# A change to a kernel

A Trainium2 kernel in raw Bass. Each change is traced through the code before it is run; then its result is given, and at the end why.

## The inputs

From the reference program:

~~~python
D_MODEL = 1024
BATCH = 1
SEQ = 256
DEPTH = 2
DEC_BATCH = 8
DEC_SEQ = 16
PAST_LEN = 512
CHUNK = 64
Q_BLOCK = 128
HEAD_DIM = 64
H_SB = 6
H_FOX = 6
H_DSA = 6
MIX_W = 6 * 64
IDX_HEADS = 4
IDX_DIM = 64
TOPK_MAX = 256
N_BRANCH = 3
D_FF = 2816
ROPE_THETA = 10000.0
EPS = 1e-6
FFN_RES = 0.5
N_MOD = 9
N_NORM = 6
SPLIT_SIZES = (3 * MIX_W, 3 * MIX_W, H_FOX, 3 * MIX_W, IDX_HEADS * IDX_DIM, IDX_DIM, IDX_HEADS, N_BRANCH * D_MODEL)
N_IN = 9 * MIX_W + H_FOX + IDX_HEADS * IDX_DIM + IDX_DIM + IDX_HEADS + N_BRANCH * D_MODEL
kernel_name = 'hybrid_streaming_sb_fox_dsa_step'
_drawn_inputs = setup_inputs
def setup_inputs(seed: int = 0) -> dict:
    key = jax.random.key(seed)
    ks = jax.random.split(key, 21)
    def nrm(k, shape):
        return jax.random.normal(k, shape, dtype=jnp.float32)
    kv_sb = (DEPTH, DEC_BATCH, PAST_LEN, H_SB, HEAD_DIM)
    kv_fox = (DEPTH, DEC_BATCH, PAST_LEN, H_FOX, HEAD_DIM)
    kv_dsa = (DEPTH, DEC_BATCH, PAST_LEN, H_DSA, HEAD_DIM)
    return {
        'x_prompt': nrm(ks[0], (BATCH, SEQ, D_MODEL)),
        'x_sample': nrm(ks[1], (DEC_BATCH, DEC_SEQ, D_MODEL)),
        'cache_sb_k': nrm(ks[2], kv_sb),
        'cache_sb_v': nrm(ks[3], kv_sb),
        'cache_fox_k': nrm(ks[4], kv_fox),
        'cache_fox_v': nrm(ks[5], kv_fox),
        'cache_fox_logf': jax.nn.log_sigmoid(1.0 + 0.5 * nrm(ks[6], (DEPTH, DEC_BATCH, PAST_LEN, H_FOX))),
        'cache_dsa_k': nrm(ks[7], kv_dsa),
        'cache_dsa_v': nrm(ks[8], kv_dsa),
        'cache_dsa_kidx': nrm(ks[9], (DEPTH, DEC_BATCH, PAST_LEN, IDX_DIM)),
        'c_prompt': nrm(ks[10], (BATCH, D_MODEL)),
        'c_sample': nrm(ks[11], (DEC_BATCH, D_MODEL)),
        'norm_g': 1.0 + 0.05 * nrm(ks[12], (DEPTH, N_NORM, D_MODEL)),
        'w_ada': nrm(ks[13], (DEPTH, D_MODEL, N_MOD * D_MODEL)) * (0.5 * D_MODEL ** -0.5),
        'b_ada': 0.02 * nrm(ks[14], (DEPTH, N_MOD * D_MODEL)),
        'ffn_w_in': nrm(ks[15], (DEPTH, 2, D_MODEL, 2 * D_FF)) * D_MODEL ** -0.5,
        'ffn_w_out': nrm(ks[16], (DEPTH, 2, D_FF, D_MODEL)) * D_FF ** -0.5,
        'w_in': nrm(ks[17], (DEPTH, D_MODEL, N_IN)) * D_MODEL ** -0.5,
        'b_forget': 1.0 + 0.1 * nrm(ks[18], (DEPTH, H_FOX)),
        'w_branch': nrm(ks[19], (DEPTH, N_BRANCH, MIX_W, D_MODEL)) * MIX_W ** -0.5,
        'w_out': nrm(ks[20], (DEPTH, D_MODEL, D_MODEL)) * D_MODEL ** -0.5,
    }
def setup_inputs(seed=0):
    import zlib
    import numpy as np
    out = dict(_drawn_inputs(seed))
    spreads = {}
    factors = {}
    for name, (base, spread) in spreads.items():
        noise = np.random.default_rng([zlib.crc32(name.encode()), seed]).standard_normal(out[name].shape)
        drawn = base * np.exp(spread * noise) if base else spread * noise
        out[name] = __import__('jax').numpy.asarray(drawn.astype(out[name].dtype))
    for name, factor in factors.items():
        out[name] = (out[name] * factor).astype(out[name].dtype)
    return out
~~~

## The kernel

This version passes the check below. Parts that the changes do not touch are left out, as marked.

~~~python
import concourse.bass as bass
from concourse import mybir
from contextlib import ExitStack, contextmanager
ALU = mybir.AluOpType
ACT = mybir.ActivationFunctionType
AXX = mybir.AxisListType.X
F32 = mybir.dt.float32
P = 128
D = 1024
KD = D // P
NPROMPT = 256
NB = 8
NT = 16
NSAMPLE = NB * NT
T = NPROMPT + NSAMPLE
TT = T // P
DEPTH = 2
PAST = 512
KEYS = PAST + NT
PC = PAST // P
NH = 6
HD = 64
NPAIR = NH // 2
MIX = NH * HD
NBR = 3
SB, FOX, DSA = range(NBR)
IH = 4
FF = 2816
NFF = FF // P
NC = 9
NMOD = 9
EPS = 1e-6
SCALE = HD ** -0.5
TOPK_P = NPROMPT // 4
TOPK_S = KEYS // 4
NEG = -1e30
TAKEN = -3e38
COL_QKV = [0, 3 * MIX, 6 * MIX + NH]
COL_F = 6 * MIX
COL_IDX = 9 * MIX + NH
NIDX = IH * HD + HD + IH
COL_GATE = COL_IDX + NIDX
GATE_FIRST = [0, 1, 2]
GATE_INDEX = [3, 4, 5]
# ... lines 45 to 53 stand in the diff
N_ADA, N_ADA_FIRST = 18, 4
PAIRS = NFF
PLAIN, AHEAD = 2, 2
PLAIN_BANK = (4, 1)
SEVENS = PAIRS - PLAIN
KF = NFF // 2
SLAB = [(0, 6), (6, 5)]
SEVEN_OUT = 3
ADA_PAIR = {(0, 0): (4, 7, 10, 13, 16, 19), (0, 1): (5, 9, 13, 17), (1, 0): (4, 7, 10, 13, 16, 19), (1, 1): ()}
ADA_BASE = {(0, 0): N_ADA_FIRST, (0, 1): N_ADA, (1, 0): N_ADA + N_ADA_FIRST, (1, 1): 2 * N_ADA}
ADA_TILE, ADA_UNIT = (4, 8), range(6)
N_ADA_PROJ = len(ADA_TILE) + len(ADA_UNIT)
COEF_NORM, COEF_GAIN = (1, 2, 3, 4, 5, 6), (2, 3, 3, 5, 6, 6)
R_IN = [0, 0]
R_OUT = [R_IN[0] + N_IN - 1, 0]
R_PROJ = R_OUT[0] + N_OUT
R_GATE = R_PROJ + N_PROJ
R_BRANCH = R_GATE + N_GATE - 1
R_WOUT = R_BRANCH + N_BRANCH
R_IN[1] = R_WOUT + N_WOUT
R_OUT[1] = R_IN[1] + N_IN - 1
RINGS = R_OUT[1] + N_OUT
PROJ = [6, 7, 9, 8, 0, 1, 2, 3, 4, 5]
PLAIN_PROJ = 3
SEVEN_PROJ = N_PROJ - PLAIN_PROJ
PROJ_ORDER = [(0, 0), (1, 0), (0, 1), (0, 2), (1, 1), (1, 2), (2, 0), (2, 1), (2, 2)]
PTILES = len(PROJ_ORDER)
HALF = T // 2
GROUP = [slice(0, HALF), slice(HALF, T)]
PROMPT_PART = [slice(0, HALF), slice(HALF, NPROMPT)]
UNIT = 4
NU = NB * NPAIR // UNIT
NSTEP = NU * NBR
NCACHE = NB * NBR
KBUF, VBUF = 3, 4
def unit_groups(s):
    return [(s // NU * NB + g // NPAIR, g % NPAIR) for g in range(s % NU * UNIT, s % NU * UNIT + UNIT)]
def unit_spans(s):
    out, i = [], 0
    while i < UNIT:
        n, a = unit_groups(s)[i]
        k = min(NPAIR - a, UNIT - i)
        out.append((i, i + k, n % NB, a))
        i += k
    return out
def last_part(s):
    before = [u for u in GATE_UNIT if u < s]
    return GATE_UNIT[max(before)] if before else None
def last_unit(n):
    return divmod(NPAIR * n + NPAIR - 1, UNIT)
assert TOPK_P % 8 == 0 and TOPK_S // 8 == 2 * NB
def program(nc, t):
    with ExitStack() as ctx:
        def sb(name, width):
            return ctx.enter_context(nc.sbuf_tensor(name, [P, width], F32))
        def sem(name):
            return ctx.enter_context(nc.semaphore(name))
        X = sb("X", KD * T)[:, :].rearrange("p (k t) -> p k t", k=KD)
        HR = sb("H", KD * T)
        H = HR[:, :].rearrange("p (k t) -> p k t", k=KD)
        BIG = sb("BIG", 24 * T)
        QR = sb("QR", 12960)
        RING = sb("RING", 2 * 4096)
        QKTR = sb("QKT", NBR * 2 * NPAIR * NPROMPT)
        QKT = QKTR[:, :].rearrange("p (r i a t) -> p r i a t", r=NBR, i=2, a=NPAIR)
        QBLKR = sb("QBLK", NBR * NPAIR * NB * 32)
        QBLK = QBLKR[:, :].rearrange(
            "p (r a b c) -> p r a b c", r=NBR, a=NPAIR, b=NB)
        OTR = sb("OT", NBR * NPAIR * T)
        OT = OTR[:, :].rearrange("p (g t) -> p g t", t=T)
        MOD = [sb(f"MOD{l}", NMOD * KD * NC)[:, :].rearrange("p (m c) -> p m c", c=NC) for l in range(DEPTH)]
        BG = [sb(f"BG{l}", 120) for l in range(DEPTH)]
        MASKR = sb("MASKS", 3 * 2 * NPROMPT)
# ... lines 127 to 208 left out
        KC = QKTR[:, 0:KBUF * PC * MIX].rearrange("p (s c w) -> p s c w", s=KBUF, c=PC)
# ... lines 210 to 224 left out
        PS = ctx.enter_context(nc.psum_tensor("PS", [P, 8, 512], F32))
# ... lines 226 to 228 left out
        def sems(name):
            return [sem(f"{name}_{g}") for g in "ab"]
# ... lines 231 to 268 left out
        k_full = [sem(f"k_full{i}") for i in range(KBUF)]
# ... lines 270 to 272 left out
        kt_ready, kt_free = sem("kt_ready"), sem("kt_free")
# ... lines 274 to 304 left out
        def _(sp):
# ... lines 306 to 400 left out
                    sp.wait_ge(y_ready[1], b * KD + KD)
                load_in(l, f, 2)
            load_first_in(0, 0)
            sp.dma_start(MASKS, t["k_masks"]).then_inc(in_k, 16)
            sp.dma_start(ROPE, t["k_rope"]).then_inc(in_k, 16)
            sp.dma_start(OWN[:, :], t["k_own"]).then_inc(in_k, 16)
            sp.dma_start(MSB[:, :], t["k_msb"]).then_inc(in_k, 16)
            sp.dma_start(MFOX[:, :], t["k_mfox"]).then_inc(in_k, 16)
            for l in range(DEPTH):
                sp.dma_start(BF[:, l * NH:(l + 1) * NH], t["b_forget"][l:l + 1, :].to_broadcast([P, NH])).then_inc(in_k, 16)
            for l in range(DEPTH):
                first_two_in(l, 0)
                swiglu_weights(l, 0)
                w = t["w_in"][l].rearrange("(k p) n -> p k n", p=P)
                for i in range(N_PROJ):
                    r = R_PROJ + i
                    if i == 0:
                        sp.wait_ge(half_used, l * 8 + 4)
                    elif i == 1:
                        sp.wait_ge(y_ready[1], 3 * l * KD + KD)
                    elif i <= 4:
                        sp.wait_ge(p_ready, l * PTILES + (4, 6, 9)[i - 2])
                    else:
                        sp.wait_ge(p2_ready, l * SEVEN_PROJ + i - 4)
                    kind = PROJ[i]
                    if kind < 9:
                        load(l, r, by_k(l, r, w, COL_QKV[kind // 3] + (kind % 3) * MIX, MIX))
                    else:
                        d = ring(l, r, KD, NIDX + NH)
                        load(l, r, [(d[:, :, 0:NIDX], w[:, :, COL_IDX:COL_IDX + NIDX]),
                                    (d[:, :, NIDX:NIDX + NH], w[:, :, COL_F:COL_F + NH])])
                    if i in (1, 2):
                        proj_ada(l, i - 1)
                    elif i >= 4:
                        proj_ada(l, i - 2)
                    if i == 4:
                        for c in range(PC):
                            sp.dma_start(LFC[:, c * 48:c * 48 + 48].rearrange("p (b h) -> p b h", b=NB),
                                         t["cache_fox_logf"][l][:, c * P:c * P + P, :].rearrange("b p h -> p b h")).then_inc(gc_full, 16)
                        for c in range(PC):
                            sp.dma_start(KIC[:, c, :].rearrange("p (b d) -> p b d", b=NB),
                                         t["cache_dsa_kidx"][l][:, c * P:c * P + P, :].rearrange("b p d -> p b d")).then_inc(ki_full, 16)
                    if i == 7:
                        sp.wait_ge(nf_stored, l * 16 + 16)
                        for b in range(NB):
                            sp.dma_start(GS[b * NH:(b + 1) * NH, PAST:KEYS],
                                         t["o_fox_logf_s"][l, b].rearrange("t h -> h t"),
                                         allow_slow_non_contiguous=True).then_inc(gn_full, 16)
                    if i == 9:
                        sp.wait_ge(g_ready, l * 2 + 2)
                        sp.dma_start(g_p, RSTD[0:NH, 0:NPROMPT]).then_inc(g_stored, 16)
                        sp.dma_start(g_s.rearrange("(g t) k -> g t k", t=NT),
                                     GX[0:48, :][:, None, :].to_broadcast([48, NT, KEYS])).then_inc(gs_stored, 16)
                def gates(g):
                    r = R_GATE + g - 1
                    if g <= 2:
                        sp.wait_ge(p2_ready, l * SEVEN_PROJ + SEVEN_PROJ - 2 + g)
                    else:
                        sp.wait_ge(gate_ready, l * 24 + 3 * (g - 1))
                    load(l, r, by_k(l, r, w, COL_GATE + g * MIX, MIX))
                for g in range(1, 4):
                    gates(g)
                sp.wait_ge(g_stored, l * 16 + 16)
                sp.wait_ge(gs_stored, l * 16 + 16)
                sp.wait_ge(is_done, l + 1)
                sp.dma_start(GB, g_p.rearrange("(o h) k -> o h k", o=1).to_broadcast([P, NH, NPROMPT])).then_inc(gb_full, 16)
                gates(4)
                gates(5)
                sp.wait_ge(stored, l * 208 + 208)
                settle(sp)
                sp.wait_ge(s_ready, l * 6 + 6)
                settle(sp)
                def load_keys(n):
# ... lines 474 to 481 stand in the diff
                for n in range(KBUF):
                    load_keys(n)
                gates(6)
                for s in range(-2, NSTEP):
                    for n in range(KBUF, NCACHE):
                        if last_unit(n - KBUF)[0] == s + 2:
                            load_keys(n)
                    if s == -1:
                        gates(7)
                    if s == max(ROUND_S):
                        sp.wait_ge(msk_ready, l * 3 + 3)
                        for b in range(NB):
                            sp.dma_start(m_s[b * NH * NT:(b + 1) * NH * NT, :].rearrange("(h t) k -> t h k", t=NT),
                                         WKS[b * NT:(b + 1) * NT, :][:, None, :].to_broadcast([NT, NH, KEYS])).then_inc(msk_stored, 16)
                w = t["w_branch"][l].rearrange("n (k p) d -> p (n k) d", p=P)
                for i in range(N_BRANCH):
                    r = R_BRANCH + i
                    if i < 2:
                        sp.wait_ge(gate_ready, l * 24 + 21 + 3 * i)
                        sp.wait_ge(msk_stored, (l + 1) * NB * 16)
                    else:
                        sp.wait_ge(br_ready, l * 24 + 6 * (i - 1))
                    load(l, r, by_k(l, r, w, i * 256, 256, k=9))
                w = t["w_out"][l].rearrange("(k p) n -> p k n", p=P)
                for i in range(N_WOUT):
                    r = R_WOUT + i
                    sp.wait_ge(br_ready, l * 24 + 18 + 6 * i)
                    load(l, r, by_k(l, r, w, i * 512, 512))
                load_first_in(l, 1)
                if l + 1 < DEPTH:
                    sp.dma_start(MASKS, t["k_masks"]).then_inc(in_k, 16)
                first_two_in(l, 1)
                swiglu_weights(l, 1)
        @block.tensor
        def _(pe):
            def full(l, r):
                n = l * RINGS + r
                pe.wait_ge(slot_full[n % 2], 32 * (n // 2 + 1))
            pe.wait_ge(in_x, 32)
            pe.wait_ge(in_id, 16)
            for g in range(6):
                pe.wait_ge(xt_free, g + 1)
                for j in range(4):
                    k, tt = 4 * (g % 2) + j, g // 2
                    mm = pe.transpose(PS[:, g % 2, j * P:(j + 1) * P],
                                      qr(tt * 1024 + k * P, P), IDENT[:, :])
                mm.then_inc(xt_ready, 1)
            pe.wait_ge(c_ready, 1)
            for k in range(KD):
                mm = pe.transpose(PS[:, 2, k * NC:(k + 1) * NC], BIG[0:NC, 3 * D + k * P:3 * D + (k + 1) * P], IDENT[0:NC, 0:NC])
            mm.then_inc(ct_ready, 1)
            pe.wait_ge(c_silu, 1)
            def sums(q, g):
                for k in range(KD):
                    j = k % 4
                    pe.wait_ge(sq_ready[g], 8 * q + k + 1)
                    mm = pe.matmul(PS[32 * j:32 * j + 32, 6 + g, 0:HALF], ONES[:, :], SQ[:, k, GROUP[g]], start=(k < 4), stop=(k >= 4))
                mm.then_inc(sums_ready[g], 1)
            def mean(q, g):
                pe.wait_ge(sums_copied[g], q + 1)
                pe.matmul(PS[:, 6 + g, 0:HALF], MEAN[:, :], VAR[:, GROUP[g]], start=True, stop=True).then_inc(ms_ready[g], 1)
            def ada_unit(w, bank=6, col=0):
                for k in range(KD):
                    for j in range(4):
                        mm = pe.matmul(PS[32 * j:32 * j + 32, bank, col:col + P], CT[:, k, :], w[:, k, j * P:(j + 1) * P],
                                       start=(k == 0), stop=(k == KD - 1))
                mm.then_inc(acc_ready, 1)
            def ada_turned(a, bank=7):
                pe.wait_ge(ar_ready, a + 1)
                pe.wait_ge(mod_free, a + 1)
                pe.transpose(PS[:, bank, 0:P], AR[:, :], IDENT[:, :]).then_inc(mod_ready, 1)
            def ada_in_turn(a):
                pe.wait_ge(ada_full, 32 * (a - N_ADA_FIRST + 1))
# ... lines 555 to 746 left out
            for l in range(DEPTH):
# ... lines 748 to 903 left out
                    mm.then_inc(is_ready, 1)
                def prompt_scores(it):
                    r, qt = it // 2, it % 2
                    if it:
                        pe.wait_ge(z_taken, l * 6 + it)
                    for h in range(NH):
                        s = slice(64 * (h % 2), 64 * (h % 2) + 64)
                        mm = pe.matmul(PS[:, 2 * (h % 2) + h // 4, (h // 2 % 2) * 256:(h // 2 % 2) * 256 + 256],
                                       QKT[s, r, 0, h // 2, qt * P:(qt + 1) * P], QKT[s, r, 1, h // 2, :],
                                       start=True, stop=True)
                    mm.then_inc(s_ready, 1)
                pe.wait_ge(it_free, l * 8 + 10)
                for h in range(IH):
                    if h >= 2:
                        pe.wait_ge(relu_ready, l * 6 + 1)
                        gate_tile(GATE_SCORE[h - 2], h - 2, 0)
                        pe.wait_ge(relu_ready, l * 6 + (h + 1))
                    for half in range(2):
                        for bp in range(4):
                            mm = pe.matmul(PS[32 * bp:32 * bp + 32, 4 + 2 * (h % 2) + half, 0:264], QIP[:, h, bp, :],
                                           KIT[:, bp, half * 264:(half + 1) * 264], start=True, stop=True)
                    mm.then_inc(is_ready, 1)
                pe.wait_ge(gate_taken, l * 24 + GATE_SCORE[-1] + 1)
                prompt_scores(0)
                pe.wait_ge(relu_ready, l * 6 + 5)
                gate_tile(GATE_PROMPT[0][0], 4, 0)
                prompt_scores(1)
                pe.wait_ge(relu_ready, l * 6 + 6)
                for i, n in enumerate(GATE_PROMPT[0][1:]):
                    gate_tile(n, 4 + i, (n, 0)[i])
                pe.wait_ge(gate_taken, l * 24 + GATE_PROMPT[0][-1] + 1)
                for it in range(6):
                    r = it // 2
                    pe.wait_ge(p_done, l * 6 + (it + 1))
                    for g in range(3):
                        n = 3 * it + g
                        if n >= 2:
                            pe.wait_ge(pt_copied, l * 18 + (n - 1))
                        for j in range(4):
                            mm = pe.transpose(PS[:, 5 + n % 2, j * P:(j + 1) * P],
                                              EP[:, 2 * g + j // 2, (j % 2) * P:(j % 2 + 1) * P], IDENT[:, :])
                        mm.then_inc(pt_ready, 1)
                    if it + 2 < 6:
                        prompt_scores(it + 2)
                    if it:
                        pe.wait_ge(po_copied, l * 6 + it)
                    pe.wait_ge(pt_copied, l * 18 + (3 * it + 3))
                    for h in range(NH):
                        for kt in range(2):
                            mm = pe.matmul(PS[64 * (h % 2):64 * (h % 2) + 64, 7, (h // 2) * P:(h // 2 + 1) * P],
                                           VT[:, r, kt, h * HD:(h + 1) * HD],
                                           PTP[:, (h % 2) * NPAIR + h // 2, kt, :],
                                           start=(kt == 0), stop=(kt == 1))
                    mm.then_inc(pv_out, 1)
                    if it == 4:
                        pe.wait_ge(gate_taken, l * 24 + GATE_PROMPT[4][0] + 1)
                    if it + 1 < 6:
                        for i, n in enumerate(GATE_PROMPT[it + 1]):
                            gate_tile(n, 4 + i, GATE_PROMPT[it][-1] + 1)
                        if len(GATE_PROMPT[it + 1]) > 1:
                            pe.wait_ge(gate_taken, l * 24 + GATE_PROMPT[it + 1][-1] + 1)
                pe.wait_ge(po_copied, l * 6 + 6)
                def turn_group(s, i, bank):
                    n, a = unit_groups(s)[i]
                    pe.wait_ge(k_full[n % KBUF], l * (NCACHE // KBUF * 16) + 16 * (n // KBUF + 1))
                    for c in range(PC):
                        mm = pe.transpose(PS[:, bank, c * P:(c + 1) * P], KC[:, n % KBUF, c, a * P:(a + 1) * P], IDENT[:, :])
                    return mm
                def part_copied(s):
                    if last_part(s):
                        n, half = last_part(s)
                        if half:
                            pe.wait_ge(gate_taken, l * 24 + n + 1)
# ... lines 977 to 984 stand in the diff
                    for i in range(3):
                        mm = turn_group(s, i, i)
                    mm.then_inc(kt_ready, 1)
                def gate_part(s):
                    n, half = GATE_UNIT[s]
                    r = R_GATE + n // 3 - 1
                    if half == 0 and n % 3 == 0:
# ... lines 992 to 998 stand in the diff
                                       start=(k == 0), stop=(k == KD - 1))
                    mm.then_inc(gate_ready if half else half_ready, 1)
                def scores(s):
                    pe.wait_ge(kt_free, 3 * (l * NSTEP + s) + 4)
                    if l or s:
                        pe.wait_ge(sz_taken, l * NSTEP + s)
                    if s >= 2:
                        pe.wait_ge(sn_copied, l * NSTEP + s - 1)
                    for half in range(2):
                        for i, (n, a) in enumerate(unit_groups(s)):
                            mm = pe.matmul(PS[32 * i:32 * i + 32, 4 + half, 0:264], QBLK[:, n // NB, a, n % NB, :],
                                           KT[s % 2][:, i, half * 264:(half + 1) * 264], start=True, stop=True)
                    mm.then_inc(ss_ready, 1)
                def values(s):
                    for n in sorted({n for n, _ in unit_groups(s)}):
                        pe.wait_ge(v_full[n % VBUF], l * (NCACHE // VBUF * 32) + 32 * (n // VBUF + 1))
                    pe.wait_ge(ou_ready, l * NSTEP + s + 1)
                    if l or s:
                        pe.wait_ge(o_free, l * NSTEP + s)
                    pe.wait_ge(st_copied, l * NSTEP + s + 1)
                    pe.wait_ge(sn_copied, l * NSTEP + s + 1)
                    for c in range(PC + 1):
                        k = P if c < PC else NT
                        for i, (n, a) in enumerate(unit_groups(s)):
                            v = VC[n % VBUF][:, c, a * P:(a + 1) * P] if c < PC else VN[n % VBUF][0:NT, a * P:(a + 1) * P]
                            mm = pe.matmul(PS[32 * i:32 * i + 32, 7, 0:P], PTS[0:k, c, i * 32:(i + 1) * 32], v,
                                           start=(c == 0), stop=(c == PC))
                    mm.then_inc(pv_ready, 1)
                def output(s):
                    pe.wait_ge(ou_ready, l * NSTEP + s + 2)
                    settle(pe)
                    pe.matmul(PS[:, 7, P:P + UNIT * NT], OU[s % 2], OWN_ROW, start=True, stop=True).then_inc(o_ready, 1)
                def turn_probs(s):
                    if s < NU:
                        pe.wait_ge(ps_ready, l * NU + s + 1)
                    else:
                        pe.wait_ge(es_ready, l * NSTEP + s + 1)
                    if s:
                        pe.wait_ge(st_copied, l * NSTEP + s)
                    for c in range(PC):
                        mm = pe.transpose(PS[:, 6, c * P:(c + 1) * P], ES[s % 2][:, c * P:(c + 1) * P], IDENT[:, :])
                    mm.then_inc(st_ready, 1)
                def turn_new_probs(s):
                    if s + 1 < NSTEP:
                        pe.wait_ge(sz_taken, l * NSTEP + s + 2)
                    pe.transpose(PS[0:NT, 4, 3 * P:4 * P], ES[s % 2][:, PAST:KEYS], IDENT[:, :]).then_inc(st_ready, 1)
                def step(s):
                    if s < NSTEP:
                        scores(s)
                    if 2 <= s:
                        values(s - 2)
                    if s >= 3:
                        output(s - 3)
# ... lines 1052 to 1067 stand in the diff
                output(NSTEP - 1)
                pe.wait_ge(o_free, l * NSTEP + NSTEP + 1)
                for i in range(N_BRANCH):
                    full(l, R_BRANCH + i)
                    w = ring(l, R_BRANCH + i, 9, 256)
                    for m in range(2):
                        for n in range(NBR):
                            pe.wait_ge(br_free, l * 24 + (6 * i + 3 * m + n + 1))
                            for k in range(NPAIR):
                                mm = pe.matmul(PS[:, n, 0:T], w[:, 3 * n + k, m * P:(m + 1) * P], OT[:, 3 * n + k, :],
                                               start=(k == 0), stop=(k == NPAIR - 1))
                            mm.then_inc(br_ready, 1)
                b = 3 * l + 1
                pe.wait_ge(br_free, l * 24 + 27)
                for m in range(KD):
                    r = R_WOUT + m // 4
                    if m % 4 == 0:
                        full(l, r)
                    w = ring(l, r, KD, 512)
                    pe.wait_ge(y_free[0], 8 * b + m + 1)
                    for k in range(KD):
                        if m == 0:
                            pe.wait_ge(mg_ready, l * 8 + k + 1)
                        mm = pe.matmul(PS[:, m % 2, 0:HALF], w[:, k, (m % 4) * P:(m % 4 + 1) * P], MG[:, k, GROUP[0]],
                                       start=(k == 0), stop=(k == KD - 1))
                    mm.then_inc(y_ready[0], 1)
                for m in range(KD):
                    w = ring(l, R_WOUT + m // 4, KD, 512)
                    if m >= 4:
                        pe.wait_ge(y_free[1], 8 * b + m - 1)
                    for k in range(KD):
                        mm = pe.matmul(PS[:, 2 + (m + 2) % 4, 0:HALF], w[:, k, (m % 4) * P:(m % 4 + 1) * P], MG[:, k, GROUP[1]],
                                       start=(k == 0), stop=(k == KD - 1))
                        if m == 0 and k == 4:
                            sums(2 * b + 1, 0)
                        if m == 1 and k == 2:
                            mean(2 * b + 1, 0)
                        if m == 4 and k == 2:
                            sums(2 * b + 2, 0)
                        if m == 5 and k == 0:
                            mean(2 * b + 2, 0)
                    mm.then_inc(y_ready[1], 1)
                swiglu_in(l, 1)
                swiglu_out(l, 1)
            def turned_out(tt):
                for g in range(2):
                    n = 2 * tt + g
                    pe.wait_ge(xt_free, 6 + n + 1)
                    for j in range(4):
                        k = 4 * g + j
                        mm = pe.transpose(PS[:, g, j * P:(j + 1) * P], X[:, k, tt * P:(tt + 1) * P], IDENT[:, :])
                    mm.then_inc(xt_ready, 1)
            pe.wait_ge(y_free[0], 8 * 5 + 10)
            pe.wait_ge(x_ready[0], 56)
            turned_out(0)
            sums(11, 1)
            mean(11, 1)
            pe.wait_ge(x_ready[1], 56)
            turned_out(1)
            turned_out(2)
        @block.scalar
        def _(act):
            begin, link = chained(act, ach)
            A = nc.scalar.activation
            act.wait_ge(in_c, 32)
            A(BIG[0:NC, D:2 * D], BIG[0:NC, 0:D], ACT.Sigmoid).then_inc(c_act, 1)
            for g in range(6):
                act.wait_ge(xt_ready, g + 1)
                ins = A(X[:, 4 * (g % 2):4 * (g % 2) + 4, (g // 2) * P:(g // 2 + 1) * P],
                        PS[:, g % 2, :].rearrange("p (k t) -> p k t", k=4), ACT.Copy)
                ins.then_inc(xt_free, 1)
            act.wait_ge(xt_free, 2 + 6)
            act.sem_inc(x_turned, 1)
# ... lines 1141 to 1227 left out
            for l in range(DEPTH):
# ... lines 1229 to 1345 left out
                    begin()
                    link(A(QIT[:, :, tt * P:(tt + 1) * P], PS[:, 5 + tt, 0:2 * P].rearrange("p (a t) -> p a t", a=2), ACT.Copy))
                    A(KITP[:, tt * P:(tt + 1) * P], PS[:, 5 + tt, 2 * P:3 * P], ACT.Copy).then_inc(it_free, 1)
                take_gate(GATE_INDEX[1], 1)
                act.wait_ge(it_ready, l * 8 + 3)
                begin()
                for par in range(2):
                    s = slice(64 * par, 64 * par + 64)
                    for h in range(IH):
                        dst = QIP[s, h, :, NT * par:NT * par + NT]
                        src = PS[s, 5, h * P:(h + 1) * P].rearrange("p (i z t) -> p i z t", z=2, t=NT)[:, :, par, :]
                        ins = A(dst, src, ACT.Copy)
                        if par == 0 or h < IH - 1:
                            link(ins)
                ins.then_inc(it_free, 1)
                act.wait_ge(it_ready, l * 8 + 4)
                begin()
                src = PS[:, 6, 0:P].rearrange("p (i z t) -> p i z t", z=2, t=NT)
                link(A(KIT[0:64, :, PAST:KEYS], src[0:64, :, 0, :], ACT.Copy))
                A(KIT[64:128, :, PAST:KEYS], src[64:128, :, 1, :], ACT.Copy).then_inc(it_free, 1)
                take_gate(GATE_INDEX[2], 2)
                for bp in range(4):
                    act.wait_ge(it_ready, l * 8 + (5 + bp))
                    A(KIT[:, bp, 0:PAST], PS[:, 5 + bp % 2, :], ACT.Copy).then_inc(it_free, 1)
                act.wait_ge(g_stored, l * 16 + 16)
                act.wait_ge(gs_stored, l * 16 + 16)
                for n in range(6):
                    act.wait_ge(is_ready, l * 6 + (n + 1))
                    act.wait_ge(relu_free, l * 6 + (n + 1))
                    if n < 2:
                        A(RL.rearrange("p (h k) -> p h k", h=IH), PS[:, 2 * n:2 * n + 2, :].rearrange("p b (h k) -> p (b h) k", h=2),
                          ACT.Relu, scale=1 / 16).then_inc(relu_ready, 1)
                    else:
                        A(RL[:, 0:KEYS].rearrange("p (s k) -> p s k", s=2), PS[:, 4 + 2 * (n % 2):6 + 2 * (n % 2), 0:264],
                          ACT.Relu, scale=1 / 16).then_inc(relu_ready, 1)
                        if n in (2, 4):
                            take_gate(GATE_SCORE[n // 2 - 1], n // 2 - 1)
                def exponentials(it):
                    r = it // 2
                    z = ZP[it % 2]
                    p = 24 * (it % 2)
                    begin()
                    act.wait_ge(z_ready, l * 6 + (it + 1))
                    if r == SB:
                        for i in range(2):
                            link(A(LP[:, i * NPAIR:(i + 1) * NPAIR, :], z[i], ACT.Sigmoid, scale=-1.0))
                        for i in range(2):
                            ins = A(EP[:, i * NPAIR:(i + 1) * NPAIR, :], z[i], ACT.Sigmoid)
                            if i == 0:
                                link(ins)
                    else:
                        for h in range(NH):
                            ins = A(EP[:, h, :], z[h // NPAIR][:, h % NPAIR, :], ACT.Exp, bias=ST[:, p + h:p + h + 1],
                                    accum_out=ST[:, p + 8 + h:p + 9 + h])
                            if h < NH - 1:
                                link(ins)
                    ins.then_inc(e_ready, 1)
                take_gate(GATE_PROMPT[0][0], 4)
                exponentials(0)
                for i, n in enumerate(GATE_PROMPT[0][1:]):
                    take_gate(n, 4 + i)
                for it in range(6):
                    r = it // 2
                    for g in range(3):
                        act.wait_ge(pt_ready, l * 18 + (3 * it + g + 1))
                        A(PTP[:, 2 * g:2 * g + 2, :, :], PS[:, 5 + (3 * it + g) % 2, :].rearrange("p (h k q) -> p h k q", h=2, k=2),
                          ACT.Copy).then_inc(pt_copied, 1)
                    if it + 1 < 6:
                        exponentials(it + 1)
                    act.wait_ge(pv_out, l * 6 + (it + 1))
                    A(OT[:, 3 * r:3 * r + 3, (it % 2) * P:(it % 2 + 1) * P],
                      PS[:, 7, 0:MIX].rearrange("p (a q) -> p a q", a=NPAIR), ACT.Copy).then_inc(po_copied, 1)
                    if it + 1 < 6:
# ... lines 1419 to 1429 stand in the diff
                    n, half = GATE_UNIT[s]
                    if half:
                        act.wait_ge(gate_ready, l * 24 + n + 1)
                    else:
                        act.wait_ge(half_ready, l * GATE_HALVES + n - GATE_FIRST_UNIT)
                    A(G[:, n, GROUP[half]], PS[:, 3, 0:HALF], ACT.Copy).then_inc(gate_taken if half else half_taken, 1)
                def step(s):
                    e = ES[s % 2]
                    p = s % 4
                    if s < NSTEP:
                        begin()
                        act.wait_ge(zs_ready, l * NSTEP + s + 3)
                        if s < NU:
                            link(A(LS, ZS, ACT.Sigmoid, scale=-1.0))
                            A(e, ZS, ACT.Sigmoid).then_inc(es_ready, 1)
                        else:
                            A(e, ZS, ACT.Exp, bias=ST[:, p:p + 1], accum_out=ST[:, 8 + p:9 + p]).then_inc(es_ready, 1)
                    if PROBS_ACT and 1 <= s <= NU:
                        act.wait_ge(st_ready, 2 * (l * NSTEP + s - 1) + 1)
# ... lines 1449 to 1465 stand in the diff
                for m in range(KD):
                    g = G[:, m::KD, :]
                    A(g, g, ACT.Sigmoid).then_inc(gate_open, 1)
                b = 3 * l + 1
                nc.scalar.preload_act_table_set("natural_log_exp_and_others")
                act.wait_ge(coef_ready, COEF_GAIN[b])
                for m in range(KD):
                    take_y(b, m, 0)
                rstd(2 * b + 1, 0)
                take_y(b, 0, 1)
                take_y(b, 1, 1)
                squares_of_x(b + 1, 0, range(4))
                take_y(b, 2, 1)
                squares_of_x(b + 1, 0, range(4, KD))
                take_y(b, 3, 1)
                rstd(2 * b + 2, 0)
                take_y(b, 4, 1)
                modulate_prompt(b + 1, 0, range(4))
                take_y(b, 5, 1)
                modulate_prompt(b + 1, 0, range(4, KD))
                take_y(b, 6, 1)
                take_y(b, 7, 1)
                take_rest(b)
                swiglu_in(l, 1)
                take_ffn(l, 1)
                if l + 1 < DEPTH:
                    take_rest(b + 1)
            def taken_out(tt):
                for g in range(2):
                    n = 2 * tt + g
                    act.wait_ge(xt_ready, 6 + n + 1)
                    A(YOUT[:, tt * D + g * 512:tt * D + g * 512 + 512], PS[:, g, :], ACT.Copy).then_inc(xt_free, 1)
                act.wait_ge(xt_free, 8 + 2 * tt + 2)
                if tt < 2:
                    act.dma_start(t["o_y_p"][0, tt * P:(tt + 1) * P, :], YOUT[:, tt * D:(tt + 1) * D]).then_inc(out_stored, 16)
                else:
                    act.dma_start(t["o_y_s"].rearrange("b t d -> (b t) d"), YOUT[:, tt * D:(tt + 1) * D]).then_inc(out_stored, 16)
            taken_out(0)
            rstd(11, 1)
            taken_out(1)
            taken_out(2)
            act.wait_ge(out_stored, 48)
        @block.gpsimd
        def _(pool):
            for l in range(DEPTH):
                def load_values(n):
                    r, b = divmod(n, NB)
                    cv = t[("cache_sb_v", "cache_fox_v", "cache_dsa_v")[r]]
                    pool.dma_start(VC[n % VBUF], cv[l, b].rearrange("(c p) h d -> p c (h d)", p=P)).then_inc(v_full[n % VBUF], 16)
                def load_new_values(n):
                    r, b = divmod(n, NB)
                    nv = t[("o_sb_v_s", "o_fox_v_s", "o_dsa_v_s")[r]]
                    pool.dma_start(VN[n % VBUF][0:NT, :], nv[l, b].rearrange("t h d -> t (h d)")).then_inc(v_full[n % VBUF], 16)
                def load_bias(s):
                    if s < NU + 2:
                        pool.wait_ge(zs_ready, l * NSTEP + s + 1)
                    else:
                        pool.wait_ge(bx_free, l * 2 * NU + s - NU - 1)
                    if s == NU + 1:
                        pool.wait_ge(ps_ready, (l + 1) * NU)
                    settle(pool)
                    rows = (g_s, m_s)[s // NU - FOX]
                    pool.dma_start(BX[s % 2], rows[s % NU * P:(s % NU + 1) * P, :]).then_inc(bx_full[s % 2], 16)
                pool.wait_ge(p_done, l * 6 + 2)
                load_values(0)
                pool.wait_ge(z_taken, l * 6 + 4)
                load_values(1)
                pool.wait_ge(po_copied, l * 6 + 6)
                pool.wait_ge(stored, l * 208 + 208)
                load_new_values(0)
                load_new_values(1)
                for n in range(2, VBUF):
                    load_values(n)
                    load_new_values(n)
                for s in range(NSTEP):
# ... lines 1541 to 1545 left out
                    for n in range(VBUF, NCACHE):
                        if last_unit(n - VBUF)[0] == s - 1:
# ... lines 1548 to 1552 left out
        def _(dve):
            begin, link = chained(dve, vch)
            V = nc.vector
            for s, n in ((xt_free, 2), (gu_free, 3), (y_free[0], 2), (y_free[1], 2), (mod_free, 1), (bg_free, 1), (p_free, 3), (qk_free, 2),
                         (it_free, 2), (relu_free, 1), (o_free, 1), (kt_free, 1), (pv_ready, 2), (ou_ready, 1), (br_free, 3),
# ... lines 1558 to 1820 left out
            def choose(qt, rounds):
                for _ in range(rounds):
# ... lines 1823 to 1840 left out
            for l in range(DEPTH):
# ... lines 1842 to 2044 left out
                def step(s):
# ... lines 2046 to 2074 left out
                    if s in ROUND_S:
                        choose_some(sum(n for i, n in ROUND_S.items() if i < s), ROUND_S[s])
                    if s == max(ROUND_S):
# ... lines 2078 to 2131 left out
def kernel(**inputs):
# ... lines 2133 to 2143 left out
    return tuple(r.results[0][n] for n, _ in _OUTS)
~~~

## The check

Each version is built for the chip and then run in the instruction-level simulator with its race detector on. The run must end, and the outputs must be finite and agree with the reference within bounds. A version can fail by a data race, a semaphore race, a deadlock, NaN or inf, wrong values, a read of memory that it has not written, or a refusal by the build. The simulator fills memory that was never written with NaN and refuses most reads of bytes that still belong to an earlier tile.

## Change 1, to the kernel above

~~~diff
--- before.py
+++ after.py
@@ -45,9 +45,9 @@
 GATE_SCORE = [6, 7]
 GATE_PROMPT = [[8, 9, 10], [11, 12], [13], [14], [15], [16]]
 GATE_FIRST_UNIT = 17
-GATE_UNIT = {u: (18 + i // 2, i % 2) for i, u in enumerate((0, 1, 2, 4, 5, 7, 9, 11, 13, 15, 17, 18))}
+GATE_UNIT = {u: (18 + i // 2, i % 2) for i, u in enumerate((0, 1, 3, 4, 6, 7, 9, 10, 12, 13, 15, 16))}
 ROUND_P = {0: 2, 2: 3, 3: 3}
-ROUND_S = {0: 1, 1: 2, 2: 2, 4: 2, 5: 2, 6: 1, 7: 3, 8: 1, 9: 3}
+ROUND_S = {0: 2, 1: 2, 3: 2, 4: 2, 5: 1, 6: 3, 7: 3, 9: 2}
 GATE_HALVES = len(GATE_UNIT) // 2
 PROBS_ACT = True
 N_IN, N_OUT, N_PROJ, N_GATE, N_BRANCH, N_WOUT = 11, 8, 10, 8, 4, 2
@@ -474,8 +474,8 @@
                     r, b = divmod(n, NB)
                     ck = t[("cache_sb_k", "cache_fox_k", "cache_dsa_k")[r]]
                     if n >= KBUF:
-                        u, _ = last_unit(n - KBUF)
-                        sp.wait_ge(kt_ready, 2 * (l * NSTEP + u) + 2)
+                        u, i = last_unit(n - KBUF)
+                        sp.wait_ge(kt_ready, 2 * (l * NSTEP + u) + 1 + i // 3)
                         settle(sp)
                     sp.dma_start(KC[:, n % KBUF, :, :],
                                  ck[l, b].rearrange("(c p) h d -> p c (h d)", p=P)).then_inc(k_full[n % KBUF], 16)
@@ -977,8 +977,7 @@
                         else:
                             pe.wait_ge(half_taken, l * GATE_HALVES + n - GATE_FIRST_UNIT)
                 def turn_fourth(s):
-                    pe.wait_ge(kt_free, 3 * (l * NSTEP + s) + 1)
-                    part_copied(s - 2)
+                    part_copied(s - 1)
                     turn_group(s, 3, 3).then_inc(kt_ready, 1)
                 def turn_three(s):
                     pe.wait_ge(kt_free, 3 * (l * NSTEP + s) + 1)
@@ -992,7 +991,7 @@
                         full(l, r)
                     part_copied(s)
                     if s + 2 < NSTEP:
-                        pe.wait_ge(kt_free, 3 * (l * NSTEP + s + 2) + 2)
+                        pe.wait_ge(kt_free, 3 * (l * NSTEP + s + 2) + 1)
                     w = ring(l, r, KD, MIX)
                     for k in range(KD):
                         mm = pe.matmul(PS[:, 3, 0:HALF], w[:, k, (n % 3) * P:(n % 3 + 1) * P], H[:, k, GROUP[half]],
@@ -1052,16 +1051,16 @@
                     if 1 <= s <= NSTEP:
                         turn_probs(s - 1)
                         turn_new_probs(s - 1)
-                    if s + 2 < NSTEP:
-                        turn_fourth(s + 2)
-                        turn_three(s + 2)
                     if s in GATE_UNIT:
                         gate_part(s)
+                    if s + 2 < NSTEP:
+                        turn_three(s + 2)
+                        turn_fourth(s + 2)
+                turn_three(0)
                 turn_fourth(0)
-                turn_three(0)
                 gate_tile(GATE_FIRST_UNIT, 4, GATE_FIRST_UNIT)
+                turn_three(1)
                 turn_fourth(1)
-                turn_three(1)
                 pe.wait_ge(gate_taken, l * 24 + GATE_FIRST_UNIT + 1)
                 for s in range(NSTEP + 2):
                     step(s)
@@ -1419,11 +1418,11 @@
                         for i, n in enumerate(GATE_PROMPT[it + 1]):
                             take_gate(n, (4, 5)[i])
                 def turned_fourth(s):
-                    act.wait_ge(kt_ready, 2 * (l * NSTEP + s) + 1)
+                    act.wait_ge(kt_ready, 2 * (l * NSTEP + s) + 2)
                     A(KT[s % 2][:, 3, 0:PAST], PS[:, 3, :], ACT.Copy).then_inc(kt_free, 1)
                 def turned_three(s):
                     g = s % NU * UNIT
-                    act.wait_ge(kt_ready, 2 * (l * NSTEP + s) + 2)
+                    act.wait_ge(kt_ready, 2 * (l * NSTEP + s) + 1)
                     A(KT[s % 2][:, 0:3, 0:PAST], PS[:, 0:3, :], ACT.Copy).then_inc(kt_free, 1)
                     A(KT[s % 2][:, :, PAST:KEYS], KNT[s // NU][:, g:g + UNIT, :], ACT.Copy).then_inc(kt_free, 1)
                 def take_part(s):
@@ -1449,17 +1448,17 @@
                         if s >= 2:
                             act.wait_ge(pv_ready, l * NSTEP + s + 1)
                         A(PTS[:, 0:PC, :], PS[:, 6, :].rearrange("p (c q) -> p c q", q=P), ACT.Copy).then_inc(st_copied, 1)
-                    if s + 2 < NSTEP:
-                        turned_fourth(s + 2)
-                        turned_three(s + 2)
                     if s in GATE_UNIT:
                         take_part(s)
+                    if s + 2 < NSTEP:
+                        turned_three(s + 2)
+                        turned_fourth(s + 2)
                 act.wait_ge(po_copied, l * 6 + 6)
+                turned_three(0)
                 turned_fourth(0)
-                turned_three(0)
                 take_gate(GATE_FIRST_UNIT, 4)
+                turned_three(1)
                 turned_fourth(1)
-                turned_three(1)
                 for s in range(NSTEP + 2):
                     step(s)
                 act.wait_ge(gate_taken, l * 24 + 24)
~~~

### Trace

1. Hunks, in order.
 - `GATE_UNIT`: gate halves move to units 0,1,3,4,6,7,9,10,12,13,15,16 (last were 17,18). `ROUND_S` is redistributed.
 - `load_keys`: the `kt_ready` threshold becomes `+ 1 + i // 3` (KC slots).
 - `turn_fourth`: loses its `kt_free` wait and takes `part_copied(s - 1)` (PSUM bank 3).
 - `gate_part`: the `kt_free` threshold goes from +2 to +1, still under `if s + 2 < NSTEP`.
 - PE `step`: gate part first, then three, then fourth; prologue: three, then fourth.
 - ACT: `turned_fourth` waits for +2 and `turned_three` for +1; `step` and prologue follow the PE order.

2. Constants. NU = 8*3/4 = 6 and NSTEP = 18. Enumerating `GATE_UNIT`: 0:(18,0), 1:(18,1), 3:(19,0), 4:(19,1), 6:(20,0), 7:(20,1), 9:(21,0), 10:(21,1), 12:(22,0), 13:(22,1), 15:(23,0), 16:(23,1). There are twelve entries, so GATE_HALVES stays 6. `ROUND_S` old sum: 1+2+2+2+2+1+3+1+3 = 17. New sum: 2+2+2+2+1+3+3+2 = 17. The maximum key is 9 in both, so the SP mask store stays at s = 9. The body of `choose_some` is left out.

3. `kt_free` arithmetic for l = 0. The vector engine preloads 1. Each unit adds three: the KT copy of banks 0 to 2, the KNT copy, and now last the bank 3 copy. After unit s is fully taken, the value is 3s+4. `turn_three(s)` waits for 3s+1, which is all of unit s-1, bank 3 included. Is the wait removed from `turn_fourth` missed? It follows `turn_three(s)` on the PE queue, and that wait already covers bank 3 of unit s-1. Closed.

4. `kt_ready`. Three groups give 2s+1 and the fourth gives 2s+2. ACT waits for +1 before reading `PS[:, 0:3, :]` and +2 before `PS[:, 3, :]`. These match. For KC, `last_unit(0)` = divmod(2,4) = (0,2), giving threshold 1 after groups 0 to 2, whose last one reads batch 0. `last_unit(1)` = (1,1), threshold 3. `last_unit(3)` = divmod(11,4) = (2,3), threshold 6, after the fourth. Matmuls complete in program order, so the count is sound for reuse.

5. Does a gate part collide with the fourth transpose in bank 3 at step 0? `gate_part(0)` has `part_copied(0)` = none and waits for `kt_free` 3*2+1 = 7, which is units 0 and 1 copied. Then `turn_three(2)` waits for 7, and `turn_fourth(2)` calls `part_copied(1)`: last part below 1 is unit 0, (18,0), so `half_taken` >= 1. ACT runs `take_part(0)` before `turned_three(2)`, so nothing circles. Bank 3 passes cleanly from gate to transpose.

6. Middle trip, s = 9. `gate_part(9)`: n = 21, half 0, n % 3 = 0, so `full` waits for gates(7). SP issues that at s = -1 after `gate_ready` 18, met by tile 17. `part_copied(9)` gives (20,1): `gate_taken` >= 21. `kt_free` >= 3*11+1 = 34, units 0 to 10 copied. ACT did unit 10 at the end of its step 8, which needs only PE's step 8. `turn_fourth(11)` waits for (21,0) by `half_taken` 4. There is no cycle here.

7. Last trips. At step 15, `gate_part(15)` has s+2 = 17 < 18 and waits for 3*17+1 = 52, units 0 to 16 copied. Then PE issues `turn_three(17)` and `turn_fourth(17)`; the latter writes bank 3. ACT's step 15 is, in order: Exp of 15, `take_part(15)`, `turned_three(17)` (53 and 54), `turned_fourth(17)` reading `PS[:, 3, :]` (55).
 At step 16, s+2 = 18 is not below 18, so the guard drops the `kt_free` wait. What else stands between ACT's read of bank 3 for unit 17 and the matmul write `PS[:, 3, 0:HALF]` of `gate_part(16)`?

8. PE waits in step 16, one by one.
 - `scores(16)`: `kt_free` 3*16+4 = 52, unit 16 only; 55 is needed. `sz_taken` 16 and `sn_copied` 15 concern older units.
 - `values(14)`: `ou_ready` 15 and `o_free` 14, on older units; `st_copied` 15 and `sn_copied` 15, on probabilities of unit 14.
 - `output(13)`: `ou_ready` 15.
 - `turn_probs(15)`: `es_ready` 16, ACT's Exp of 15, which ACT issues before the unit 17 copies. `st_copied` 15.
 - `turn_new_probs(15)`: `sz_taken` 17, scores of 16 taken by the vector engine, fed by PE's `scores(16)`.
 - `part_copied(16)`: unit 15, (23,0), so `half_taken` 6. That is `take_part(15)`, again before `turned_fourth(17)` on ACT.
 None is an increment that ACT makes at or after the bank 3 copy.

9. Could the vector engine carry the order indirectly? Its step body is left out. The next ACT signal after the copy is `es_ready` 17, and that Exp waits for `zs_ready` of unit 16. For `sz_taken` 17 to cover it, the release of the PSUM scores would have to follow the exponential of the same unit, although the vector engine has already moved those scores to ZS by then. Nothing printed suggests that. Before the change, units 17 and 18 were the ones past the guard, and `scores(17)` waits for 3*17+4 = 55, which closed them; unit 16 held no part.

10. What the conflict is: ACT reads all 512 columns of bank 3 while TensorE may write columns 0 to 191 of it. The Trainium skill's PSUM page says a TensorE write and a ScalarE read in one bank and quadrant at once raise a collision and give wrong data. In usual timing the score round trip through the vector engine may let the copy finish, so values could come out right, but no semaphore orders the pair. Both layers repeat it.

11. Remaining places. Ring: `R_BRANCH` load 0 waits for `gate_ready` 21 and load 1 for 24, both still met by the last parts. After the loop, `gate_taken` 24 is reached. Prologue: `part_copied(-1)` and `part_copied(0)` return none; bank 3's prompt scores have been consumed, since `po_copied` 6 is waited for. G halves are written somewhat earlier; G's placement is left out. The KT slot for s+2 is rewritten after ACT's `zs_ready` wait of unit s, as before.

12. Weighing: the swap of three and fourth, the KC thresholds and the gate chain all close. One fault remains: the gate part moved to unit 16 falls just outside the guard `s + 2 < NSTEP` and before the wait in `scores(17)`. The forecast is an unordered pair on PSUM bank 3, reported by the race detector. The residual doubt is an unseen vector-engine wait.

Verdict before the run: it fails with a data race (chance of passing: 8 in 100).

### Result

The version failed with a data race.

~~~text
PsumBankConflict: PSUM bank conflict (core 0): PE WRITE(PS) and the earlier Activation READ(PS) both use PSUM bank 3, partitions 0-31, and nothing orders them: the earlier instruction is Activation instruction #461 and engine PE is only synchronized with Activation instructions through #458.
Prior Instruction I-13217 : ACT Activation wait:S[kt_ready]>=36 out=[dt.float32@QR_set+6192:[[12960, 128], [1, 512]]] in=[dt.float32@PS_set+1536:[[4096, 128], [1, 512]], 0, 1, 0] func=ActivationFunctionType.Copy  update:S[kt_free]++1
Current Instruction I-4891 :  PE Matmult wait:S[gate_half_taken]>=6 out=[dt.float32@PS_set+1536:[[4096, 128], [1, 192]]] in=[dt.float32@H_set+192:[[3072, 128], [1, 192]], dt.float32@RING_set+256:[[8192, 128], [1, 128]]] start_tensor_calc=True stop_tensor_calc=False tile_size=(128, 128) tile_position=(0, 0) 
~~~

## Trying a fix

Steps 7 and 8 found it: the Activation read waiting for kt_ready 36 = 2*17+2 is the bank 3 copy of unit 17, instruction #461. The PE write after half_taken 6 is gate_part(16), n = 23, half 1. PE is synchronized only through #458, because the guard drops that copy's kt_free wait.

~~~diff
--- before.py
+++ after.py
@@ -991,6 +991,5 @@
                         full(l, r)
                     part_copied(s)
-                    if s + 2 < NSTEP:
-                        pe.wait_ge(kt_free, 3 * (l * NSTEP + s + 2) + 1)
+                    pe.wait_ge(kt_free, 3 * (l * NSTEP + s + 2) + 1)
                     w = ring(l, r, KD, MIX)
                     for k in range(KD):
~~~

At s = 16 the wait becomes 3*18+1 = 55 in the first layer and 109 in the second, exactly the count after the bank 3 copy of unit 17. ACT makes that copy in its step 15, from transposes PE issued in its own step 15, so no cycle forms. Other units keep their waits, since 16 is the last unit with a part. The remaining risk is a second fault in left-out lines, such as the placement of G or the redistributed rounds. Chance of passing: 90 in 100.

The patched version passed the check.

The run confirms that the wait at s = 16 is reached and that no other fault is reported; the patched version was not run on a chip. The patch cures the fault: PE now waits for the copy out of bank 3 before it writes the bank, and the wait counts of every other part stay unchanged.

## Why change 1 failed

The rule is that two engines' accesses to one bank and quadrant have to be ordered: PE may write bank 3 only after a wait that orders it after the last reader's access, whether on that reader's own increment or on a later one that depends on it. The Trainium skill's PSUM page says that a TensorE write and a ScalarE read at once on one bank and quadrant raise `PSUM_COLLISION` and give wrong data. A chip is exposed whenever the two overlap; no version was run on a chip.

In the kernel before the change, unit 16 had no part, and the parts at units 17 and 18 came after the wait in `scores(17)`.

The trace in hindsight. Steps 7 and 8 decided it, and they hold. The list in step 8 leaves out the `v_full` waits of `values(14)`; DMAs raise those, and the message shows that they do not order the pair either. Step 11 is false in "G halves are written somewhat earlier" as a general statement: the first halves of tiles 19 and 20 move later, from unit 2 to 3 and from 5 to 6, and only the halves from (21,1) on move to earlier units. It is loose in "both still met by the last parts": `gate_ready` 21 is met by tile 20, whose second half is at unit 7; only 24 needs tile 23 at unit 16. The ring conclusion stands. Step 9 rested on the left-out vector-engine body; the message settles its doubt, since it reports the pair as unordered. "Both layers repeat it" in step 10 follows from the code, but the message names only the pair in layer 0.

To carry over. When work that shares a PSUM bank is moved to other loop steps, evaluate every guarded wait at the new last steps, and compare the highest semaphore value PE has waited for, directly or through another engine's signal, with the value the last reader of that bank raises.
